# A change to a kernel

A Trainium2 kernel in raw Bass. Each change is traced through the code before it is run; then its result is given, and at the end why.

## The inputs

From the reference program:

~~~python
D_MODEL = 1024
BATCH = 1
SEQ = 256
DEPTH = 1
HEAD_DIM = 64
RWKV_HEADS = D_MODEL // HEAD_DIM
RWKV_WIDTH = RWKV_HEADS * HEAD_DIM
DECAY_LORA = 64
AAA_LORA = 64
GATE_LORA = 160
RWKV_COLS = 3 * RWKV_WIDTH + DECAY_LORA + AAA_LORA + GATE_LORA
GN_EPS = 64e-5
ATTN_PAIRS = ((128, 1), (512, 4), (2048, 16))
ATTN_GROUPS = 3
ATTN_HEADS_PER_GROUP = 4
ATTN_HEADS = ATTN_GROUPS * ATTN_HEADS_PER_GROUP
ATTN_WIDTH = ATTN_HEADS * HEAD_DIM
N_BRANCHES = 2
IN_COLS = RWKV_COLS + 3 * ATTN_WIDTH + N_BRANCHES * D_MODEL
D_FF = 2816
RMS_EPS = 1e-6
NEG_INF = -1e30
DEPTH_2 = 2
CTX_LEN = 256
GRID_W = 64
NORM_EPS = 1e-6
ML_HEADS = 4
ML_DK = 256
ML_DV = 256
ML_W = ML_HEADS * ML_DV
ML_CHUNK = 128
DA_HEADS = 8
DA_DH = 64
DA_DV = 2 * DA_DH
DA_QK_W = DA_HEADS * 2 * DA_DH
DA_V_W = DA_HEADS * DA_DV
Q_BLOCK = 128
ROPE_BASE = 10000.0
FN_GROUPS = 4
FN_GC = 256
FN_W = FN_GROUPS * FN_GC
N_BRANCH = 3
D_FF_2 = -(-8 * D_MODEL // (3 * 256)) * 256
D_IN = sum(IN_SPLITS)
def setup_inputs(seed=0):
    out = dict(first_inputs(seed))
    for name, value in second_inputs(seed + 1).items():
        if name != "x":
            out[name + "_2"] = value
    return out
def setup_inputs(seed=0):
    import zlib
    import numpy as np
    out = dict(_drawn_inputs(seed))
    spreads = {}
    factors = {'b_gate': 4.469,
     'rwkv_w2': 8.0,
     'rwkv_a0': 5.036,
     'rwkv_k_k': 2.939,
     'rwkv_ln_b': 8.0,
     'attn_q_norm': 8.0,
     'attn_k_norm': 8.0,
     'norm_g_2': 5.396,
     'ml_head_g_2': 8.0,
     'da_lam_2': 3.852,
     'da_head_g_2': 8.0,
     'final_g_2': 2.789}
    for name, (base, spread) in spreads.items():
        noise = np.random.default_rng([zlib.crc32(name.encode()), seed]).standard_normal(out[name].shape)
        drawn = base * np.exp(spread * noise) if base else spread * noise
        out[name] = __import__('jax').numpy.asarray(drawn.astype(out[name].dtype))
    for name, factor in factors.items():
        out[name] = (out[name] * factor).astype(out[name].dtype)
    return out
~~~

## The kernel

This version passes the check below. Parts that the changes do not touch are left out, as marked.

~~~python
import math
from contextlib import ExitStack
import concourse.bass as bass
from concourse import mybir
F32 = mybir.dt.float32
ALU = mybir.AluOpType
ACT = mybir.ActivationFunctionType
AX = mybir.AxisListType
P = 128
D = 1024
KT = D // P
T = 256
FF = 2816
FT = FF // P
SLOTS = 3
SLAB = 32 * P
DOWN = FT * P
CHUNK = 16
NCH = T // CHUNK
# ... lines 20 to 22 left out
def stage_list():
    out = []
    def add(name, slabs, done, act, dve, down=False):
        out.append((name, slabs, DOWN if down else SLAB, done, act, dve))
# ... lines 27 to 30 left out
        for half in range(2):
            add(f"{name}_gate{half}", 1, 4, 4, 0)
            add(f"{name}_proj{half}", 1, 4, 0, 4)
    ffn("ffn1")
    for n in ("r", "k", "v"):
# ... lines 36 to 41 stand in the diff
    merge("dil")
    add("mix_out", 2, 4, 0, 4)
# ... lines 44 to 50 stand in the diff
        merge(p + "ml")
        for n in ("q", "k", "v"):
# ... lines 53 to 59 left out
class Stage:
# ... lines 61 to 63 left out
        self.done0, self.act0, self.dve0 = done0, act0, dve0
# ... lines 65 to 67 left out
    def slot(self, j):
        return (self.slab0 + j) % SLOTS
    def landed(self, j, i):
        return ((self.slab0 + j) // SLOTS + 1 + i) * 16
def make_stages():
    st, order = {}, []
# ... lines 74 to 76 left out
        st[name] = s
# ... lines 78 to 83 left out
ST, ORDER = make_stages()
# ... lines 85 to 99 left out
class Tally:
# ... lines 101 to 109 left out
    def wait(self, name, k=1):
        self.n[name] = self.n.get(name, 0) + k
        self.eng.wait_ge(self.sems[name], self.at(name))
    def step(self, ins):
        ins.then_inc(self.sems[self.own], 1)
        self.wait(self.own)
    def out(self, ins, name):
        ins.then_inc(self.sems[name], 1)
        self.wait(name)
    def skip(self, name, k=1):
        self.n[name] = self.n.get(name, 0) + k
    def loop(self, i, per):
        self.i, self.per, self.start = i, per, dict(self.n)
    def end(self, iters):
        for name, per in self.per.items():
            assert self.n.get(name, 0) - self.start.get(name, 0) == per, (name, per, self.n.get(name, 0), self.start.get(name, 0))
            self.n[name] = self.start.get(name, 0) + per * iters
        for name in self.n:
            assert name in self.per or self.n[name] == self.start.get(name, 0), name
        self.i = None
PCOL = {}
def param_columns():
# ... lines 132 to 140 stand in the diff
        n += k
    return n
NPAR = param_columns()
CC = {"ident": 0, "ones": 128, "pair": 256}
# ... lines 145 to 152 stand in the diff
            "landed0", "landed1", "landed2", "loads", "block2_free", "consts2", "out_done",
            "tile_done", "act_out", "dve_out", "silu_ready",
            "act_steps", "dve_steps",
            "squares_ready", "sums_ready", "means_ready", "roots_ready", "h_ready", "x_ready",
            "shift_staged", "shift_done", "lora_ready", "rwkv_in_ready", "rwkv_mid",
# ... lines 158 to 163 stand in the diff
        def sb(name, n):
            return ctx.enter_context(nc.sbuf_tensor(name, [P, n], F32))
# ... lines 166 to 177 stand in the diff
            base = PCOL[name][0]
            return par[:, base + k:base + k + n]
        def tiles(buf, base, n, width):
            return buf[:, base:base + n * width].rearrange("p (k t) -> p k t", k=n)
        def bc(ap, dim, n):
            shape = list(ap.shape)
# ... lines 184 to 186 left out
        X2, H2, G2 = tiles(X, 0, KT, 2 * T), tiles(H, 0, KT, 2 * T), tiles(G, 0, KT, 2 * T)
        HALF = KT * T
        def wtile(st, j, q, n=P):
            base = st.slot(j) * SLAB + q * P
            return ring[:, base:base + n]
        def slot(k):
            return A[:, k * HALF:(k + 1) * HALF]
        def slot3(k):
# ... lines 195 to 201 stand in the diff
        def used_by(slab):
            for st in ORDER:
# ... lines 204 to 224 left out
        ROWS_GI = A[:, 17936:18448]
        ROWS_NCM = A[:, 18448:18960]
# ... lines 227 to 233 stand in the diff
            return (ROWS_GI, ROWS_EM)[n]
        ROWS0 = 16400
# ... lines 236 to 239 left out
        def _(sp):
            sp.dma_start(X1, x_in).then_inc(S["loads"], 16)
            sp.dma_start(par[:, :], par_in).then_inc(S["loads"], 16)
# ... lines 243 to 251 stand in the diff
                        sp.wait_ge(S["tile_done"], used_by(st.slab0 + j - SLOTS) + i * SLOTS * st.done)
                    src = (wide_in, st.wide0) if st.words == SLAB else (down_in, st.down0)
# ... lines 254 to 256 left out
                    sp.dma_start(ring[:, base:base + st.words], view).then_inc(S[f"landed{st.slot(j)}"], 16)
                over_slabs(sp, st.slabs, load, SLOTS)
        @block.tensor
        def _(pe):
            t = Tally(pe, S, None)
            mm = nc.tensor.matmul
# ... lines 263 to 269 stand in the diff
                if st.dve0:
                    pe.wait_ge(S["dve_out"], st.dve0)
            def arrived(st, j, i=0):
                pe.wait_ge(S[f"landed{st.slot(j)}"], st.landed(j, i))
            def project(st, rhs, n, kt=KT, drains=None):
                enter(st)
                def body(j, i):
                    arrived(st, j, i)
                    for c in range(4):
                        if j >= 1:
                            name, pos = drains[c]
                            per = st.act if name == "act_out" else st.dve
                            base = st.act0 if name == "act_out" else st.dve0
                            pe.wait_ge(S[name], base + per * (j - 1) + pos + 1 + i * (SLOTS * per))
                        for k in range(kt):
                            last = matmul(bank[c][:, 0:n], wtile(st, j, c * kt + k), rhs(k), start=k == 0, stop=k == kt - 1)
                        last.then_inc(S["tile_done"], 1)
                over_slabs(pe, st.slabs, body, 1)
            by_act = [("act_out", c) for c in range(4)]
            by_dve = [("dve_out", c) for c in range(4)]
            by_pairs = [("dve_out", c % 2) for c in range(4)]
            def project_tokens(st, lhs, n_tok, width, groups=4):
                enter(st)
                for j in range(st.slabs):
                    arrived(st, j)
                    for q in range(n_tok):
# ... lines 296 to 302 left out
                        last.then_inc(S["tile_done"], 1)
# ... lines 304 to 322 left out
                    last.then_inc(S["tile_done"], 1)
# ... lines 324 to 342 left out
                last.then_inc(S["tile_done"], 1)
# ... lines 344 to 348 left out
            for j in range(KT):
                for c in range(3):
# ... lines 351 to 362 left out
                    last.then_inc(S["tile_done"], 1)
            for _ in range(2):
                t.wait("act_for_pe" if _ == 0 else "dve_for_pe")
# ... lines 366 to 369 left out
            stg = X[:, HALF:HALF + 896].rearrange("p (a c) -> p a c", a=7)
            tok = X[:, HALF + 896:HALF + 1408].rearrange("p (a c) -> p a c", a=4)
            gram = H[:, HALF:HALF + 1024].rearrange("p (g a c) -> p g a c", g=2, a=4)
            ark = H[:, HALF + 1024:HALF + 1280].rearrange("p (g c) -> p g c", g=2)
            mt = H[:, HALF + 1280:HALF + 1536].rearrange("p (g c) -> p g c", g=2)
            q8 = H[:, HALF + 1536:HALF + 1792].rearrange("p (g c) -> p g c", g=2)
            p2 = G[:, HALF:HALF + 512].rearrange("p (g a c) -> p g a c", g=2, a=2)
            p4 = G[:, HALF + 512:HALF + 1024].rearrange("p (g a c) -> p g a c", g=2, a=2)
            wn = G[:, HALF + 1024:HALF + 1408].rearrange("p (a c) -> p a c", a=3)
            vb = C[:, C1_N:C1_N + 1024].rearrange("p (g n) -> p g n", g=2)
# ... lines 380 to 448 stand in the diff
                for c in range(4):
# ... lines 450 to 454 left out
            project(ST["dil_qk"], lambda k: H1[:, k], T, drains=by_act)
            project_tokens(ST["dil_v"], lambda k, q: H1[:, k, q * P:(q + 1) * P], 2, 384)
            for half in range(2):
                if half == 0:
                    t.wait("act_for_pe")
# ... lines 460 to 467 left out
            def dil_scores(h):
                if h >= 2:
                    t.wait("probs_in")
                rows = slice(64 * (h % 2), 64 * (h % 2) + 64)
# ... lines 472 to 504 left out
            pe.wait_ge(S["dve_out"], ST["mix_out"].dve0)
            t.wait("dve_for_pe")
            project(ST["mix_out"], lambda k: G1[:, k], T, drains=by_dve)
            norm_sums(T)
            ffn("ffn2", H1, T)
            pe.wait_ge(S["consts2"], 32)
            for la in range(2):
# ... lines 512 to 519 stand in the diff
                project(ST[p + "ml_q"], lambda k: H2[:, k, 0:nq], nq, drains=by_act)
                project(ST[p + "ml_k"], lambda k: H2[:, k], 2 * T, drains=by_act)
# ... lines 522 to 561 left out
                merge(p + "ml", H2, tiles(A, 0, KT, 2 * T), nq)
# ... lines 563 to 616 left out
                dft_t = tiles(C, C2["dft_t"], 2, 512)
# ... lines 618 to 647 left out
        def _(act):
            t = Tally(act, S, "act_steps")
            af = nc.scalar.activation
            def tiles_of(st, body):
                def one(j, i):
                    for c in range(st.act):
                        act.wait_ge(S["tile_done"], st.done0 + st.done * j + c + 1 + i * (SLOTS * st.done))
                        ins = body(c, j, i)
                        ins.then_inc(S["act_out"], 1)
                        act.wait_ge(S["act_out"], st.act0 + st.act * j + c + 1 + i * (SLOTS * st.act))
                over_slabs(act, st.slabs, one, 0)
# ... lines 659 to 671 left out
                        act.wait_ge(S["tile_done"], st.done0 + 4 * j + c + 1 + i * (4 * SLOTS))
# ... lines 673 to 695 left out
                        act.wait_ge(S["tile_done"], st.done0 + st.done * j + c + 1)
# ... lines 697 to 706 left out
            for q in range(24):
                j, c = q // 3, q % 3
                act.wait_ge(S["tile_done"], st.done0 + q + 1)
# ... lines 710 to 731 left out
            t.out(af(slot(sL), G[:, HALF:2 * HALF], ACT.Exp), "act_for_dve")
# ... lines 733 to 746 stand in the diff
            st = ST["dil_qk"]
            qk = tiles(A, 3072, 12, T)
            act.wait_ge(S["dve_out"], st.dve0)
            for j in range(3):
                for c in range(4):
                    act.wait_ge(S["tile_done"], st.done0 + 4 * j + c + 1)
                    af(qk[:, 4 * j + c], bank[c][:, 0:T], ACT.Copy).then_inc(S["act_out"], 1)
# ... lines 754 to 773 left out
            for la in range(2):
# ... lines 775 to 783 stand in the diff
                qT, kT = tiles(A, 0, KT, 2 * T), tiles(A, 4096, KT, 2 * T)
# ... lines 785 to 810 left out
                act.wait_ge(S["dve_out"], ST[p + "da_q"].dve0)
# ... lines 812 to 853 left out
        def _(dve):
            t = Tally(dve, S, "dve_steps")
            tt, ts, stt = nc.vector.tensor_tensor, nc.vector.tensor_scalar, nc.vector.scalar_tensor_tensor
            mul, add, sub = ALU.mult, ALU.add, ALU.subtract
            def tiles_of(st, body, cs=(0, 1, 2, 3)):
                def one(j, i):
                    for n, c in enumerate(cs):
                        dve.wait_ge(S["tile_done"], st.done0 + st.done * j + c + 1 + i * (SLOTS * st.done))
                        ins = body(n, j, i)
                        ins.then_inc(S["dve_out"], 1)
                        dve.wait_ge(S["dve_out"], st.dve0 + st.dve * j + n + 1 + i * (SLOTS * st.dve))
                over_slabs(dve, st.slabs, one, 0)
# ... lines 866 to 871 left out
            def norm(x, h, width, gain):
                r = rstd(width)
                for k in range(KT):
                    ins = stt(h[:, k], x[:, k, 0:width], pc(gain, k), r, mul, mul)
# ... lines 876 to 885 stand in the diff
                        t.step(stt(h[:, k, cols], x[:, k, cols], g4[:, which, k, s:s + 1], r[:, cols], mul, mul))
                        ins = ts(h[:, k, cols], h[:, k, cols], a3[:, 24 * which + k, s:s + 1], None, add)
                        if k < KT - 1 or s < width // T - 1:
                            t.step(ins)
                t.out(ins, "h_ready")
            silu_count = [0]
            def ffn(name, x, width, gate=None):
# ... lines 893 to 895 left out
                def one(j, i):
                    for c in range(2):
                        dve.wait_ge(S["tile_done"], st.done0 + 4 * j + 2 + c + 1 + i * (4 * SLOTS))
                        dve.wait_ge(S["silu_ready"], base + 2 * j + c + 1 + i * (2 * SLOTS))
                        dst = A[:, bass.ds((2 * j + c) * width + i * (2 * SLOTS * width), width)]
                        tt(dst, tmp[:, c], bank[2 + c][:, 0:width], mul).then_inc(S["dve_out"], 1)
# ... lines 902 to 904 left out
                dve.wait_ge(S["dve_out"], st.dve0)
                for j in range(KT):
                    dve.wait_ge(S["tile_done"], st.done0 + j + 1)
# ... lines 908 to 916 left out
                    ins.then_inc(S["dve_out"], 1)
                    dve.wait_ge(S["dve_out"], st.dve0 + j + 1)
# ... lines 919 to 924 left out
                        dve.wait_ge(S["tile_done"], st.done0 + c + 1)
# ... lines 926 to 932 left out
            def say(name):
                t.out(nc.vector.memset(stat[0:1, 139:140], 0.0), name)
# ... lines 935 to 993 left out
            gram = H[:, HALF:HALF + 1024].rearrange("p (g a c) -> p g a c", g=2, a=4)
            gramf = H[:, HALF:HALF + 1024].rearrange("p (g a) -> p g a", g=2)
            ark = H[:, HALF + 1024:HALF + 1280].rearrange("p (g c) -> p g c", g=2)
            mtf = H[:, HALF + 1280:HALF + 1536]
            mt = mtf.rearrange("p (g c) -> p g c", g=2)
            q8 = H[:, HALF + 1536:HALF + 1792]
            p2 = G[:, HALF:HALF + 512]
            p4 = G[:, HALF + 512:HALF + 1024]
            wn = G[:, HALF + 1024:HALF + 1408]
            vb = C[:, C1_N:C1_N + 1024].rearrange("p (g h n) -> p g h n", g=2, h=8)
            ub = C[:, C1_N + 1024:C1_N + 2048].rearrange("p (g n) -> p g n", g=2)
            state = C[:, C1_N + 2048:C1_N + 2560]
            om = G[:, HALF + 1408:HALF + 1920]
# ... lines 1007 to 1009 left out
            nc.vector.memset(stat[0:1, 139:140], 0.0).then_inc(S["chunk_free"], 1)
# ... lines 1011 to 1019 stand in the diff
                    t.step(tt(ark[:, g], bank[2 + g][:, 0:128], C[:, C1["ark"]:C1["ark"] + 128], mul))
                t.out(tt(mt, gram[:, :, 1], bc(ident, 1, 2), add), "gram_ready")
                t.wait("tok_ready")
                for g in range(2):
                    t.step(tt(vb[:, g], bc(tok_v[:, 64 * g:64 * g + 64], 1, 8), head.rearrange("p (h n) -> p h n", h=8), mul))
                t.wait("pow_psum")
                t.out(copy(p2, bank[5][:, :]), "pow_ready")
# ... lines 1027 to 1057 stand in the diff
            mean, var, root = stat[:, 0:32], stat[:, 64:96], stat[:, 32:64]
            t.step(nc.vector.tensor_reduce(mean, o3, axis=AX.X, op=add))
# ... lines 1060 to 1078 left out
            for j in range(2):
                for q in range(2):
                    dve.wait_ge(S["tile_done"], st.done0 + 2 * j + q + 1)
                    copy(v1[:, q, j * 384:(j + 1) * 384], bank[q][:, 0:384]).then_inc(S["dve_out"], 1)
            dve.wait_ge(S["dve_out"], st.dve_end)
# ... lines 1084 to 1151 left out
            dve.wait_ge(S["consts2"], 32)
            t.step(copy(X2[:, :, T:], H2[:, :, T:]))
            for la in range(2):
# ... lines 1155 to 1163 stand in the diff
                lq = pc(p + "lam", 0, 4).rearrange("p (a b) -> p a b", b=2)
                t.out(tt(lam_in[0:64, :], lq[0:64, :, 0], lq[0:64, :, 1], mul), "dve_for_pe")
                t.wait("act_for_dve")
# ... lines 1167 to 1173 stand in the diff
                gsrc = pc(p + "gate_w", 0, 128).rearrange("p (k n) -> p k n", k=KT)
# ... lines 1175 to 1184 left out
                for d in range(2):
                    fr, ir = slice(64 * d + 32, 64 * d + 36), slice(64 * d, 64 * d + 4)
                    def seq(ap, s, d=d):
                        lo = T * s
                        cols = ap[:, lo:lo + T]
                        return cols if d == 0 else cols[:, ::-1]
                    end = (2 * T - 1) if d == 0 else T
# ... lines 1192 to 1212 left out
                def num_out(h, d):
                    for q in range(qtiles):
# ... lines 1215 to 1220 left out
                        dst = y2[:, q, h * 256:(h + 1) * 256]
# ... lines 1222 to 1225 left out
                for h in range(4):
                    t.wait("scores")
# ... lines 1228 to 1234 stand in the diff
                            if s < 3:
                                t.step(ins)
# ... lines 1237 to 1319 left out
                for j in range(2):
                    st = ST[p + "out"]
                    for c in range(4):
                        dve.wait_ge(S["tile_done"], st.done0 + 4 * j + c + 1)
# ... lines 1324 to 1327 left out
                            if s < nq // T - 1:
                                t.step(ins)
# ... lines 1330 to 1336 stand in the diff
            norm(X2, H1, T, "final_g")
            say("dve_for_act")
def constants():
# ... lines 1340 to 1344 left out
    idx = np.arange(P)
# ... lines 1346 to 1357 left out
    for g, (win, dil) in enumerate(((128, 1), (512, 4), (2048, 16))):
        span = win // dil
        for q in range(2):
            d = (q * P + idx)[:, None] - np.arange(T)[None, :]
# ... lines 1362 to 1396 stand in the diff
    f = np.float32
    wide, down = [], []
# ... lines 1399 to 1407 left out
    def stationary(w):
        for n0 in range(0, w.shape[1], 512):
            put(cols(w, n0, n0 + 512))
    def moving(w, width):
        for n0 in range(0, w.shape[1], width):
            put(w[:, n0:n0 + width].reshape(KT, P, width).transpose(1, 0, 2))
# ... lines 1414 to 1419 left out
        for half in range(2):
# ... lines 1421 to 1425 left out
    for n in range(3):
        stationary(w[:, n * D:(n + 1) * D])
    put(cols(np.concatenate([w[:, 3072:3360], np.zeros((D, 96), f)], axis=1), 0, 384))
# ... lines 1429 to 1434 stand in the diff
    moving(w[:, 3360 + 1536:gate0], 384)
    merge(w[:, gate0 + D:gate0 + 2 * D], g["w_proj_attn"][0])
    stationary(g["w_out"][0])
# ... lines 1438 to 1444 stand in the diff
        moving(w[:, 2 * D:3 * D], 512)
        stationary(w[:, 3 * D:4 * D])
# ... lines 1447 to 1456 left out
    par = np.zeros((P, NPAR), f)
    def column(name, v):
        n0, n = PCOL[name]
        v = v.reshape(-1)
        if v.size % P:
            v = np.concatenate([v, np.zeros(P - v.size % P, f)])
        par[:, n0:n0 + n] = v.reshape(-1, P).T
    for name, key in (("ffn1_norm", "ffn1_norm"), ("mix_norm", "mix_norm"), ("b_gate", "b_gate"), ("mu", "rwkv_mu"), ("w0", "rwkv_w0"),
# ... lines 1465 to 1477 stand in the diff
        n0 = PCOL[f"l{la}_gate_b"][0]
# ... lines 1479 to 1506 left out
~~~

## The check

Each version is built for the chip and then run in the instruction-level simulator with its race detector on. The run must end, and the outputs must be finite and agree with the reference within bounds. A version can fail by a data race, a semaphore race, a deadlock, NaN or inf, wrong values, a read of memory that it has not written, or a refusal by the build. The simulator fills memory that was never written with NaN and refuses most reads of bytes that still belong to an earlier tile. The race detector takes semaphore waits and drains, with what follows from them, as order. Queue order serves between TensorE's matmuls and transposes, except in the row-tile case below; on another engine it does not order a compute instruction's write after an earlier compute instruction's read, whatever the distance. It also counts as data races, when nothing orders them, two engines on one PSUM bank and 32-partition quadrant, reads included; two matmuls from different row tiles of one tiling mode into one bank and quadrant; and two Pool instructions in which different Q7 cores both read or both write the same 16 partitions, the cores being counted from each operand's start partition. A wait on an engine's compute instruction covers its earlier compute instructions. Most reads of SBUF or PSUM bytes last written under another tensor's name are refused, padding included.

## Change 1, to the kernel above

~~~diff
--- before.py
+++ after.py
@@ -36,6 +36,7 @@
         add("rwkv_" + n, 2, 4, 4, 0)
     add("rwkv_lora_in", 1, 3, 3, 0)
     add("rwkv_lora_out", 1, 24, 24, 0)
+    add("ada", 24, 1, 0, 0)
     merge("rwkv")
     add("dil_qk", 3, 4, 4, 0)
     add("dil_v", 2, 2, 0, 2)
@@ -44,7 +45,6 @@
     ffn("ffn2")
     for la in range(2):
         p = f"l{la}_"
-        add(p + "ada", 12, 4, 0, 4)
         for n in ("q", "k", "v"):
             add(p + "ml_" + n, 2, 4, 4, 0)
         add(p + "ml_o", 2, 4, 4, 0)
@@ -132,9 +132,9 @@
     n = 0
     spec = [("ffn1_norm", 8), ("mix_norm", 8), ("b_gate", 16), ("mu", 27), ("w0", 8), ("a0", 8), ("k_k", 8), ("k_a", 8),
             ("r_k", 8), ("ln_w", 8), ("ln_b", 8), ("q_norm", 1), ("k_norm", 1), ("ffn2_norm", 8), ("final_g", 8),
-            ("c", 16)]
+            ("c", 16), ("b_ada", 96)]
     for la in range(2):
-        spec += [(f"l{la}_b_ada", 48), (f"l{la}_norm_g", 16), (f"l{la}_ml_g", 8), (f"l{la}_da_g", 8),
+        spec += [(f"l{la}_norm_g", 16), (f"l{la}_ml_g", 8), (f"l{la}_da_g", 8),
                  (f"l{la}_gate_b", 1), (f"l{la}_lam", 4), (f"l{la}_gate_w", 128)]
     for name, k in spec:
         PCOL[name] = (n, k)
@@ -145,8 +145,9 @@
 C_COMMON = 384
 C1 = {"gram": 0, "ark": 512, "head": 640, "reset": 1152, "dil": 1408}
 C1_N = 1408 + 1536
-C2 = {"ml": 0, "dft_t": 4096, "dft_c": 5120, "cos": 6144, "sin": 6400, "perm": 6656}
-C2_N = 6784
+C2 = {"ml": 0, "dft_t": 1792, "dft_c": 2816, "cos": 3840, "sin": 4096, "perm": 4352}
+C2_N = 4480
+CHUNK_WORDS = 2560
 def program(nc, x_in, ctx_in, wide_in, down_in, par_in, const_in, const1_in, const2_in, out, dbg=None):
     with ExitStack() as ctx:
         sem_names = [
@@ -158,6 +159,7 @@
             "pe_for_act", "pe_for_dve", "act_for_pe", "act_for_dve", "dve_for_pe", "dve_for_act",
             "chunk_staged", "tok_psum", "tok_ready", "gram_psum", "gram_ready", "pow_psum", "pow_ready",
             "scan_psum", "u_ready", "o_psum", "s_ready", "chunk_free",
+            "cond_ready", "ada_rows", "ada_psum", "ada_free",
             "scores", "probs_in", "probs", "pt_psum", "pt_ready", "pv_psum", "pv_out", "weights_out",
         ]
         S = {n: ctx.enter_context(nc.semaphore(n)) for n in sem_names}
@@ -166,12 +168,15 @@
         ring = sb("weights", SLOTS * SLAB)
         par = sb("params", NPAR)
         com = sb("common", C_COMMON)
-        C = sb("masks", C2_N)
+        C = sb("masks", max(C2_N, C1_N + CHUNK_WORDS))
         X = sb("x_T", KT * 2 * T)
         H = sb("h_T", KT * 2 * T)
         G = sb("merged_T", KT * 2 * T)
         A = sb("arena", 20480)
         small = sb("small", 400)
+        ada_all = sb("modulation", 2 * 96)
+        ada_row = sb("modulation_row", 512)
+        cond = sb("conditions", 16)
         bank = [ctx.enter_context(nc.psum_tensor(f"bank{b}", [P, 512], F32)) for b in range(8)]
         ident, ones, pair = com[:, 0:128], com[:, 128:256], com[:, 256:384]
         def pc(name, k=0, n=1):
@@ -195,7 +200,6 @@
             return slot(k).rearrange("p (k t) -> p k t", k=KT)
         sR, sA, sB, sK, sBH, sKH, sV, sL, sAA, sG = range(10)
         dec = small[:, 0:128]
-        ada = small[:, 128:224]
         gs = small[:, 224:256]
         lam = small[:, 256:260]
         stat = small[:, 260:400]
@@ -227,7 +231,7 @@
         ROWS_EM = A[:, 18960:19472]
         ROWS_1 = A[:, 19472:19984]
         ML_COLS = A[:, 19984:20048].rearrange("p (n c d h) -> p n c d h", n=2, c=4, d=2)
-        small_c = small[:, 0:16].rearrange("p (k s) -> p k s", k=KT)
+        small_c = cond[:, :].rearrange("p (k s) -> p k s", k=KT)
         lam_in = small[:, 16:18]
         Y_ML = 12304
         def rows_gi_em(n):
@@ -243,9 +247,9 @@
             sp.dma_start(com[:, :], const_in).then_inc(S["loads"], 16)
             sp.dma_start(C[:, 0:C1_N], const1_in).then_inc(S["loads"], 16)
             for n, st in enumerate(ORDER):
-                if st.name == "l0_ada":
+                if st.name == "l0_ml_q":
                     sp.wait_ge(S["block2_free"], 1)
-                    sp.dma_start(C[:, :], const2_in).then_inc(S["consts2"], 16)
+                    sp.dma_start(C[:, 0:C2_N], const2_in).then_inc(S["consts2"], 16)
                     sp.dma_start(H2[:, :, T:], ctx_in).then_inc(S["consts2"], 16)
                 def load(j, i, st=st):
                     if st.slab0 + j >= SLOTS:
@@ -263,7 +267,7 @@
             def matmul(out, lhsT, rhs, start=True, stop=True):
                 return mm(out, lhsT, rhs, start=start, stop=stop, skip_group_check=True)
             def transpose(out, in_):
-                return matmul(out, in_, ident[0:in_.shape[0], 0:in_.shape[0]])
+                return nc.tensor.transpose(out, in_, ident[0:in_.shape[0], 0:in_.shape[0]])
             def enter(st):
                 if st.act0:
                     pe.wait_ge(S["act_out"], st.act0)
@@ -380,69 +384,102 @@
             ub = C[:, C1_N + 1024:C1_N + 2048].rearrange("p (g n) -> p g n", g=2)
             state = C[:, C1_N + 2048:C1_N + 2560]
             t.wait("rwkv_in_ready")
-            with pe.Fori(0, NCH) as i:
-                t.loop(i, {"chunk_staged": 1, "tok_ready": 1, "gram_ready": 1, "pow_ready": 7, "u_ready": 1, "s_ready": 1})
-                t.wait("chunk_staged")
-                for n, a in enumerate((1, 4, 5, 6)):
-                    last = transpose(bank[4][:, n * P:(n + 1) * P], stg[:, a])
-                last.then_inc(S["tok_psum"], 1)
-                for g in range(2):
-                    lo = 64 * g
-                    rows = slice(lo, lo + 64)
-                    matmul(bank[g][:, 0:256], stg[rows, 2], X[rows, HALF:HALF + 256])
-                    matmul(bank[g][:, 256:512], stg[rows, 1], X[rows, HALF + 256:HALF + 512])
-                    last = matmul(bank[2 + g][:, 0:128], stg[rows, 3], stg[rows, 0])
-                last.then_inc(S["gram_psum"], 1)
-                t.wait("gram_ready")
-                for g in range(2):
-                    matmul(bank[5][:, g * 256:g * 256 + 128], gram[:, g, 2], gram[:, g, 1])
-                    last = matmul(bank[5][:, g * 256 + 128:g * 256 + 256], gram[:, g, 1], gram[:, g, 2])
-                last.then_inc(S["pow_psum"], 1)
-                t.wait("pow_ready")
-                for g in range(2):
-                    last = matmul(bank[6][:, g * P:(g + 1) * P], p2[:, g, 1], mt[:, g])
-                last.then_inc(S["pow_psum"], 1)
-                for g in range(2):
-                    matmul(bank[7][:, g * 256:g * 256 + 128], p2[:, g, 1], p2[:, g, 0])
-                    last = matmul(bank[7][:, g * 256 + 128:g * 256 + 256], p2[:, g, 0], p2[:, g, 1])
-                last.then_inc(S["pow_psum"], 1)
-                t.wait("pow_ready", 2)
-                for g in range(2):
-                    last = matmul(bank[6][:, g * P:(g + 1) * P], p4[:, g, 1], mt[:, g])
-                last.then_inc(S["pow_psum"], 1)
-                for g in range(2):
-                    last = matmul(bank[5][:, g * P:(g + 1) * P], p4[:, g, 0], p4[:, g, 1])
-                last.then_inc(S["pow_psum"], 1)
-                t.wait("pow_ready", 2)
-                for g in range(2):
-                    last = matmul(bank[6][:, g * P:(g + 1) * P], q8[:, g], mt[:, g])
-                last.then_inc(S["pow_psum"], 1)
-                t.wait("pow_ready")
-                t.wait("tok_ready")
-                for g in range(2):
-                    matmul(bank[7][64 * g:64 * g + 64, 0:P], tok[:, 0, 64 * g:64 * g + 64], mt[:, g])
-                for g in range(2):
-                    last = matmul(bank[7][:, (1 + g) * P:(2 + g) * P], gram[:, g, 3], mt[:, g])
-                last.then_inc(S["pow_psum"], 1)
-                t.wait("pow_ready")
-                for g in range(2):
-                    rows = slice(64 * g, 64 * g + 64)
-                    matmul(bank[g][:, :], wn[rows, 0], state[rows, :], stop=False)
-                    last = matmul(bank[g][:, :], wn[:, 1 + g], vb[:, g], start=False)
-                last.then_inc(S["scan_psum"], 1)
-                for g in range(2):
-                    rows = slice(64 * g, 64 * g + 64)
-                    matmul(bank[2 + g][:, :], stg[rows, 0], state[rows, :], stop=False)
-                    matmul(bank[2 + g][:, :], ark[:, g], vb[:, g], start=False, stop=False)
-                t.wait("u_ready")
-                for g in range(2):
-                    rows = slice(64 * g, 64 * g + 64)
-                    matmul(bank[4][rows, :], tok[:, 1, rows], ub[:, g], stop=False)
-                    matmul(bank[4][rows, :], tok[:, 2, rows], vb[:, g], start=False)
-                    last = matmul(bank[2 + g][:, :], gram[:, g, 0], ub[:, g], start=False)
-                last.then_inc(S["o_psum"], 1)
-                t.wait("s_ready")
-            t.end(NCH)
+            ada_st = ST["ada"]
+            def ada_products(j, i, k0):
+                if k0 == 0:
+                    arrived(ada_st, j, i)
+                    t.wait("ada_free")
+                for k in (k0, k0 + 1):
+                    last = matmul(bank[7][0:2, :], small_c[:, k], ring[:, ada_st.slot(j) * SLAB + k * 512:ada_st.slot(j) * SLAB + (k + 1) * 512],
+                                  start=k == 0, stop=k == KT - 1)
+                if k0 == KT - 2:
+                    last.then_inc(S["tile_done"], 1)
+            def ada_columns():
+                t.wait("ada_rows")
+                for c in range(4):
+                    last = matmul(bank[7][:, 2 * c:2 * c + 2], ada_row[0:2, c * P:(c + 1) * P], ident[0:2, 0:2])
+                last.then_inc(S["ada_psum"], 1)
+            def meanwhile(point, i):
+                for j, first in enumerate((0, 5, 10)):
+                    if point == first + 5:
+                        ada_columns()
+                for j, first in enumerate((0, 5, 10)):
+                    if first <= point < first + 4:
+                        ada_products(j, i, 2 * (point - first))
+            pe.wait_ge(S["cond_ready"], 1)
+            with pe.Fori(0, NCH // 2) as i:
+                t.loop(i, {"chunk_staged": 2, "tok_ready": 2, "gram_ready": 2, "pow_ready": 14, "u_ready": 2, "s_ready": 2,
+                           "ada_free": 3, "ada_rows": 3})
+                for half in range(2):
+                    t.wait("chunk_staged")
+                    for n, a in enumerate((1, 4, 5, 6)):
+                        last = transpose(bank[4][:, n * P:(n + 1) * P], stg[:, a])
+                    last.then_inc(S["tok_psum"], 1)
+                    for g in range(2):
+                        lo = 64 * g
+                        rows = slice(lo, lo + 64)
+                        matmul(bank[g][:, 0:256], stg[rows, 2], X[rows, HALF:HALF + 256])
+                        matmul(bank[g][:, 256:512], stg[rows, 1], X[rows, HALF + 256:HALF + 512])
+                        last = matmul(bank[2 + g][:, 0:128], stg[rows, 3], stg[rows, 0])
+                    last.then_inc(S["gram_psum"], 1)
+                    meanwhile(8 * half + 0, i)
+                    t.wait("gram_ready")
+                    for g in range(2):
+                        matmul(bank[5][:, g * 256:g * 256 + 128], gram[:, g, 2], gram[:, g, 1])
+                        last = matmul(bank[5][:, g * 256 + 128:g * 256 + 256], gram[:, g, 1], gram[:, g, 2])
+                    last.then_inc(S["pow_psum"], 1)
+                    meanwhile(8 * half + 1, i)
+                    t.wait("pow_ready")
+                    for g in range(2):
+                        last = matmul(bank[6][:, g * P:(g + 1) * P], p2[:, g, 1], mt[:, g])
+                    last.then_inc(S["pow_psum"], 1)
+                    for g in range(2):
+                        matmul(bank[5][:, g * 256:g * 256 + 128], p2[:, g, 1], p2[:, g, 0])
+                        last = matmul(bank[5][:, g * 256 + 128:g * 256 + 256], p2[:, g, 0], p2[:, g, 1])
+                    last.then_inc(S["pow_psum"], 1)
+                    meanwhile(8 * half + 2, i)
+                    t.wait("pow_ready", 2)
+                    for g in range(2):
+                        last = matmul(bank[6][:, g * P:(g + 1) * P], p4[:, g, 1], mt[:, g])
+                    last.then_inc(S["pow_psum"], 1)
+                    t.wait("tok_ready")
+                    for g in range(2):
+                        last = matmul(bank[4][:, g * P:(g + 1) * P], p4[:, g, 0], p4[:, g, 1])
+                    last.then_inc(S["pow_psum"], 1)
+                    meanwhile(8 * half + 3, i)
+                    t.wait("pow_ready", 2)
+                    for g in range(2):
+                        last = matmul(bank[6][:, g * P:(g + 1) * P], q8[:, g], mt[:, g])
+                    last.then_inc(S["pow_psum"], 1)
+                    meanwhile(8 * half + 4, i)
+                    t.wait("pow_ready")
+                    for g in range(2):
+                        matmul(bank[5][64 * g:64 * g + 64, 0:P], tok[:, 0, 64 * g:64 * g + 64], mt[:, g])
+                    for g in range(2):
+                        last = matmul(bank[5][:, (1 + g) * P:(2 + g) * P], gram[:, g, 3], mt[:, g])
+                    last.then_inc(S["pow_psum"], 1)
+                    meanwhile(8 * half + 5, i)
+                    t.wait("pow_ready")
+                    for g in range(2):
+                        rows = slice(64 * g, 64 * g + 64)
+                        matmul(bank[g][:, :], wn[rows, 0], state[rows, :], stop=False)
+                        last = matmul(bank[g][:, :], wn[:, 1 + g], vb[:, g], start=False)
+                    last.then_inc(S["scan_psum"], 1)
+                    for g in range(2):
+                        rows = slice(64 * g, 64 * g + 64)
+                        matmul(bank[2 + g][:, :], stg[rows, 0], state[rows, :], stop=False)
+                        matmul(bank[2 + g][:, :], ark[:, g], vb[:, g], start=False, stop=False)
+                    meanwhile(8 * half + 6, i)
+                    t.wait("u_ready")
+                    for g in range(2):
+                        rows = slice(64 * g, 64 * g + 64)
+                        matmul(bank[4][rows, :], tok[:, 1, rows], ub[:, g], stop=False)
+                        matmul(bank[4][rows, :], tok[:, 2, rows], vb[:, g], start=False)
+                        last = matmul(bank[2 + g][:, :], gram[:, g, 0], ub[:, g], start=False)
+                    last.then_inc(S["o_psum"], 1)
+                    meanwhile(8 * half + 7, i)
+                    t.wait("s_ready")
+            t.end(NCH // 2)
             t.wait("dve_for_pe")
             o_tok = slot(sL).rearrange("p (c f) -> p c f", c=NCH)
             for b in range(4):
@@ -512,8 +549,6 @@
                 nq = 2 * T if la == 0 else T
                 p = f"l{la}_"
                 qtiles = nq // P
-                t.wait("act_for_pe")
-                project(ST[p + "ada"], lambda k: small_c[:, k], 2, drains=by_dve)
                 t.wait("dve_for_pe")
                 matmul(bank[5][:, 0:2], ones[0:64, :], lam_in[0:64, :]).then_inc(S["pe_for_act"], 1)
                 norm_sums(2 * T)
@@ -733,14 +768,22 @@
             stg = X[:, HALF:HALF + 896]
             tok = X[:, HALF + 896:HALF + 1408]
             q7 = A[:, 0:7 * HALF].rearrange("p (a t) -> p a t", a=7 * KT)
+            t.out(af(cond[:, :], pc("c", 0, 16), ACT.Silu), "cond_ready")
             t.wait("rwkv_in_ready")
-            with act.Fori(0, NCH) as i:
-                t.loop(i, {"chunk_free": 1, "chunk_staged": 1, "tok_psum": 1, "tok_ready": 1})
+            ada_st = ST["ada"]
+            def ada_out_row(j, i):
+                act.wait_ge(S["tile_done"], ada_st.done0 + j + 1 + i * SLOTS)
+                t.out(af(ada_row[0:2, :], bank[7][0:2, :], ACT.Copy), "ada_rows")
+            with act.Fori(0, NCH // 2) as i:
+              t.loop(i, {"chunk_free": 2, "chunk_staged": 2, "tok_psum": 2, "tok_ready": 2, "ada_rows": 3})
+              for half in range(2):
                 t.wait("chunk_free")
-                t.out(af(stg.rearrange("p (a t) -> p a t", a=7 * KT), q7[:, :, bass.ds(i * CHUNK, CHUNK)], ACT.Copy), "chunk_staged")
+                t.out(af(stg.rearrange("p (a t) -> p a t", a=7 * KT), q7[:, :, bass.ds(i * (2 * CHUNK) + half * CHUNK, CHUNK)], ACT.Copy), "chunk_staged")
                 t.wait("tok_psum")
                 t.out(af(tok, bank[4][:, :], ACT.Copy), "tok_ready")
-            t.end(NCH)
+                for j in ((0,), (1, 2))[half]:
+                    ada_out_row(j, i)
+            t.end(NCH // 2)
             t.wait("dve_for_act")
             t.out(af(stat[:, 32:64], stat[:, 64:96], ACT.Sqrt), "act_for_dve")
             merge("rwkv", T, bias=("b_gate", 0), gates_at=sA * HALF)
@@ -775,9 +818,6 @@
                 nq = 2 * T if la == 0 else T
                 qtiles = nq // P
                 p = f"l{la}_"
-                if la == 0:
-                    act.wait_ge(S["dve_out"], ST[p + "ada"].dve0)
-                t.out(af(small[:, 0:16], pc("c", 0, 16), ACT.Silu), "act_for_pe")
                 t.wait("pe_for_act")
                 t.out(af(lam[:, 0:2], bank[5][:, 0:2], ACT.Exp), "act_for_dve")
                 norm(X2, 2 * T)
@@ -876,10 +916,10 @@
                     if k < KT - 1:
                         t.step(ins)
                 t.out(ins, "h_ready")
-            def norm_mod(x, h, width, which):
+            def norm_mod(x, h, width, which, la):
                 r = rstd(width)
                 g4 = gs.rearrange("p (w k s) -> p w k s", w=2, k=KT)
-                a3 = ada.rearrange("p (k s) -> p k s", s=2)
+                a3 = ada_all[:, la * 96:(la + 1) * 96].rearrange("p (k s) -> p k s", s=2)
                 for k in range(KT):
                     for s in range(width // T):
                         cols = slice(s * T, (s + 1) * T)
@@ -1011,9 +1051,16 @@
             dve.wait_ge(S["chunk_free"], 1)
             say("rwkv_in_ready")
             copy = nc.vector.tensor_copy
-            with dve.Fori(0, NCH) as i:
-                t.loop(i, {"gram_psum": 1, "gram_ready": 1, "tok_ready": 1, "pow_psum": 7, "pow_ready": 7, "scan_psum": 1,
-                           "u_ready": 1, "o_psum": 1, "s_ready": 1, "chunk_free": 1, "dve_steps": 14})
+            def ada_add(j, i):
+                t.wait("ada_psum")
+                dst = ada_all[:, bass.ds(8 * j + i * (8 * SLOTS), 8)].rearrange("p (c s) -> p c s", s=2)
+                bias = par[:, bass.ds(PCOL["b_ada"][0] + 4 * j + i * (4 * SLOTS), 4)].unsqueeze(2).to_broadcast([P, 4, 2])
+                t.out(tt(dst, bank[7][:, 0:8].rearrange("p (c s) -> p c s", s=2), bias, add), "ada_free")
+            say("ada_free")
+            with dve.Fori(0, NCH // 2) as i:
+              t.loop(i, {"gram_psum": 2, "gram_ready": 2, "tok_ready": 2, "pow_psum": 14, "pow_ready": 14, "scan_psum": 2,
+                         "u_ready": 2, "o_psum": 2, "s_ready": 2, "chunk_free": 2, "dve_steps": 28, "ada_psum": 3, "ada_free": 3})
+              for half in range(2):
                 t.wait("gram_psum")
                 for g in range(2):
                     t.step(tt(gramf[:, g], bank[g][:, :], C[:, C1["gram"]:C1["gram"] + 512], mul))
@@ -1027,31 +1074,36 @@
                 t.wait("pow_psum")
                 t.out(tt(mtf, mtf, bank[6][:, 0:256], add), "pow_ready")
                 t.wait("pow_psum")
-                t.out(copy(p4, bank[7][:, :]), "pow_ready")
+                t.out(copy(p4, bank[5][:, :]), "pow_ready")
+                if half == 1:
+                    ada_add(1, i)
                 t.wait("pow_psum")
                 t.out(tt(mtf, mtf, bank[6][:, 0:256], add), "pow_ready")
                 t.wait("pow_psum")
-                t.out(copy(q8, bank[5][:, 0:256]), "pow_ready")
+                t.out(copy(q8, bank[4][:, 0:256]), "pow_ready")
                 t.wait("pow_psum")
                 t.out(tt(mtf, mtf, bank[6][:, 0:256], add), "pow_ready")
                 t.wait("pow_psum")
-                t.out(copy(wn, bank[7][:, 0:384]), "pow_ready")
+                t.out(copy(wn, bank[5][:, 0:384]), "pow_ready")
+                if half == 0:
+                    ada_add(0, i)
                 t.wait("scan_psum")
                 t.step(tt(ub[:, 0], bank[0][:, :], head, mul))
                 t.out(tt(ub[:, 1], bank[1][:, :], head, mul), "u_ready")
                 s3 = state.rearrange("p (h n) -> p h n", h=8)
                 t.wait("o_psum")
-                t.step(tt(s3, s3, dec.rearrange("p (k c) -> p k c", k=KT)[:, :, bass.ds(i, 1)].to_broadcast([P, 8, 64]), mul))
+                t.step(tt(s3, s3, dec.rearrange("p (k c) -> p k c", k=KT)[:, :, bass.ds(i * 2 + half, 1)].to_broadcast([P, 8, 64]), mul))
                 t.step(tt(state, state, bank[4][:, :], add))
                 for g in range(2):
                     t.step(tt(om, bank[2 + g][:, :], head, mul))
-                    t.step(nc.vector.tensor_reduce(slot(sL)[:, bass.ds(i * P + g * 64, 64)], om.rearrange("p (h n) -> p n h", h=8),
+                    t.step(nc.vector.tensor_reduce(slot(sL)[:, bass.ds(i * (2 * P) + half * P + g * 64, 64)], om.rearrange("p (h n) -> p n h", h=8),
                                                    axis=AX.X, op=add))
                 t.step(copy(stat[0:1, 138:139], stat[0:1, 139:140]))
                 t.out(copy(stat[0:1, 138:139], stat[0:1, 139:140]), "s_ready")
                 t.out(copy(stat[0:1, 138:139], stat[0:1, 139:140]), "chunk_free")
-            t.skip("chunk_free", 1) if False else None
-            t.end(NCH)
+                if half == 1:
+                    ada_add(2, i)
+            t.end(NCH // 2)
             o3 = slot(sL).rearrange("p (u n) -> p u n", n=64)
             sq = slot(sBH)
             sq3 = sq.rearrange("p (u n) -> p u n", n=64)
@@ -1155,9 +1207,7 @@
                 nq = 2 * T if la == 0 else T
                 qtiles = nq // P
                 p = f"l{la}_"
-                a3 = ada.rearrange("p (k s) -> p k s", s=2)
-                tiles_of(ST[p + "ada"], lambda c, j, i: ts(ada[:, bass.ds(8 * j + 2 * c + i * (8 * SLOTS), 2)], bank[c][:, 0:2],
-                                                          par[:, bass.ds(PCOL[p + "b_ada"][0] + 4 * j + c + i * (4 * SLOTS), 1)], None, add))
+                a3 = ada_all[:, la * 96:(la + 1) * 96].rearrange("p (k s) -> p k s", s=2)
                 g4 = gs.rearrange("p (w k s) -> p w k s", w=2, k=KT)
                 for w in range(2):
                     t.step(stt(g4[:, w], a3[:, 24 * w + 8:24 * w + 16], 1.0, bc(pc(p + "norm_g", 8 * w, 8), 2, 2), add, mul))
@@ -1167,7 +1217,7 @@
                 t.step(tt(lam[:, 2:3], lam[:, 1:2], lam[:, 0:1], sub))
                 t.step(ts(lam[:, 2:3], lam[:, 2:3], -LAM_INIT[la], None, add))
                 say("x_ready")
-                norm_mod(X2, H2, 2 * T, 0)
+                norm_mod(X2, H2, 2 * T, 0, la)
                 say("dve_for_act")
                 gw = tiles(G, 0, KT, P)
                 t.step(nc.vector.memset(G[:, 0:KT * P], 0.0))
@@ -1228,7 +1278,7 @@
                     for d in range(2):
                         at = G[:, d * 2048:(d + 1) * 2048].rearrange("p (s q) -> p s q", s=4)
                         for s in range(4):
-                            mask = C[:, C2["ml"] + (4 * d + s) * 512:C2["ml"] + (4 * d + s) * 512 + nq]
+                            mask = C[:, C2["ml"] + 896 * d + 384 - s * P:C2["ml"] + 896 * d + 384 - s * P + nq]
                             t.out(stt(at[:, s, 0:nq], bank[d][:, 0:nq], ML_COLS[:, 0, s, d, h:h + 1], mask, add, ALU.min), "dve_for_act")
                             t.wait("act_for_dve")
                             ins = tt(at[:, s, 0:nq], at[:, s, 0:nq], bank[4 + s][:, 0:nq], mul)
@@ -1330,7 +1380,7 @@
                         ins.then_inc(S["dve_out"], 1)
                         dve.wait_ge(S["dve_out"], st.dve0 + 4 * j + c + 1)
                 say("x_ready")
-                norm_mod(X2, H2, nq, 1)
+                norm_mod(X2, H2, nq, 1, la)
                 ffn(p + "ffn", X2, nq, gate=lambda k, s: a3[:, 40 + k, s:s + 1])
                 if la == 1:
                     say("x_ready")
@@ -1362,35 +1412,31 @@
             ok = (d >= 0) & (d % dil == 0) & (d // dil <= span)
             c1[:, 1408 + g * 512 + q * T:1408 + g * 512 + (q + 1) * T] = np.where(ok, 0.0, -1e30)
     c2 = np.zeros((P, C2_N), f)
-    tok = np.arange(2 * T)
+    r0, c0 = idx[:, None], idx[None, :]
+    t0, d0 = C2["dft_t"], C2["dft_c"]
     for d in range(2):
-        for s in range(4):
-            key = s * P + idx
-            key_ctx = (key >= T)[:, None]
-            q_ctx = (tok >= T)[None, :]
-            order = (key[:, None] <= tok[None, :]) if d == 0 else (key[:, None] >= tok[None, :])
-            ok = np.where(key_ctx == q_ctx, order, key_ctx & ~q_ctx)
-            c2[:, (4 * d + s) * 512:(4 * d + s + 1) * 512] = np.where(ok, 0.0, -1e30)
+        ok = (r0 <= c0) if d == 0 else (r0 >= c0)
+        c2[:, d * 896 + 384:d * 896 + 512] = np.where(ok, 0.0, -1e30)
     n = np.arange(T)
     ang = 2 * np.pi * ((n[:, None] * n[None, :]) % T) / T
     cos, sin = np.cos(ang) / 16.0, np.sin(ang) / 16.0
     for k in range(2):
-        c2[:, 4096 + k * 512:4096 + k * 512 + 256] = cos[k * P:(k + 1) * P]
-        c2[:, 4096 + k * 512 + 256:4096 + (k + 1) * 512] = sin[k * P:(k + 1) * P]
-        c2[:, 5120 + k * 256:5120 + (k + 1) * 256] = cos[k * P:(k + 1) * P]
-        c2[:, 5632 + k * 256:5632 + (k + 1) * 256] = -sin[k * P:(k + 1) * P]
+        c2[:, t0 + k * 512:t0 + k * 512 + 256] = cos[k * P:(k + 1) * P]
+        c2[:, t0 + k * 512 + 256:t0 + (k + 1) * 512] = sin[k * P:(k + 1) * P]
+        c2[:, d0 + k * 256:d0 + (k + 1) * 256] = cos[k * P:(k + 1) * P]
+        c2[:, d0 + 512 + k * 256:d0 + 512 + (k + 1) * 256] = -sin[k * P:(k + 1) * P]
     nf = 16
     inv = (f(10000.0) ** (-np.arange(nf, dtype=f) / f(nf))).astype(f)
     rr = np.repeat(np.arange(T // 64, dtype=f), 64)
     cc = np.tile(np.arange(64, dtype=f), T // 64)
     a = np.concatenate([rr[:, None] * inv, cc[:, None] * inv], axis=-1)
-    c2[:, 6144:6400] = np.cos(a).T[idx % 32]
-    c2[:, 6400:6656] = np.sin(a).T[idx % 32]
+    c2[:, C2["cos"]:C2["cos"] + T] = np.cos(a).T[idx % 32]
+    c2[:, C2["sin"]:C2["sin"] + T] = np.sin(a).T[idx % 32]
     for m in range(P):
         if m % 64 < 32:
-            c2[m + 32, 6656 + m] = -1.0
+            c2[m + 32, C2["perm"] + m] = -1.0
         else:
-            c2[m - 32, 6656 + m] = 1.0
+            c2[m - 32, C2["perm"] + m] = 1.0
     return common, c1, c2
 def layout(inputs):
     import numpy as np
@@ -1429,6 +1475,8 @@
     wa2 = np.concatenate([g["rwkv_w2"][0], g["rwkv_a2"][0]], axis=0)
     g2 = g["rwkv_g2"][0]
     put(np.concatenate([wa2, g2[0:P], np.concatenate([g2[P:], np.zeros((96, D), f)], axis=0)], axis=1))
+    for la in range(2):
+        moving(g["w_ada_2"][la], 512)
     gate0 = 3360 + 3 * 768
     merge(w[:, gate0:gate0 + D], g["w_proj_rwkv"][0])
     stationary(w[:, 3360:3360 + 1536])
@@ -1438,7 +1486,6 @@
     ffn(g["ffn2_w_in"][0], g["ffn2_w_out"][0])
     for la in range(2):
         w = g["w_in_2"][la]
-        stationary(g["w_ada_2"][la])
         o = 4112
         stationary(w[:, 0:D])
         stationary(w[:, D:2 * D])
@@ -1465,13 +1512,13 @@
                       ("a0", "rwkv_a0"), ("k_k", "rwkv_k_k"), ("k_a", "rwkv_k_a"), ("r_k", "rwkv_r_k"), ("ln_w", "rwkv_ln_w"),
                       ("ln_b", "rwkv_ln_b"), ("ffn2_norm", "ffn2_norm"), ("final_g", "final_g_2")):
         column(name, g[key])
+    column("b_ada", g["b_ada_2"])
     column("q_norm", np.concatenate([g["attn_q_norm"][0]] * 2))
     column("k_norm", np.concatenate([g["attn_k_norm"][0]] * 2))
     n0 = PCOL["c"][0]
     par[:, n0:n0 + 16:2] = g["c_2"][0].reshape(KT, P).T
     par[:, n0 + 1:n0 + 16:2] = g["c_ctx_2"].reshape(KT, P).T
     for la in range(2):
-        column(f"l{la}_b_ada", g["b_ada_2"][la])
         column(f"l{la}_norm_g", g["norm_g_2"][la])
         column(f"l{la}_ml_g", g["ml_head_g_2"][la])
         column(f"l{la}_da_g", g["da_head_g_2"][la])
~~~

### Trace

1. The hunks in order.
 - Stages: one `ada` stage (24 slabs, 1 done each) before `merge("rwkv")`; both `l{la}_ada` stages go.
 - `PCOL`: one `b_ada` of 96 columns.
 - `C2`: mask area 4096 to 1792 words; `C` sized by a maximum.
 - Four semaphores; tensors `ada_all`, `ada_row`, `cond`.
 - SP: `consts2` trigger moves to `l0_ml_q`.
 - `transpose` becomes `nc.tensor.transpose`.
 - PE scan: two chunks per trip, bank 7 work moves to banks 5 and 4, ada matmuls are interleaved in bank 7.
 - ACT and DVE scans: same halving, row copy, bias add.
 - Block 2: ada projection and Silu removed; sliding `ml` mask; new constants and layout.

2. Space and columns. `C` shrinks from 6784 to max(4480, 2944+2560) = 5504 words. `ada_all`, `ada_row` and `cond` add 192+512+16 = 720, so the net is 560 words less. `CHUNK_WORDS` = 1024+1024+512 covers `vb`, `ub` and `state`. `b_ada` of 96 replaces two of 48.

3. Layout. `moving(g["w_ada_2"][la], 512)` gives 12 slabs per layer of [128, 8·512] = 4096 words, equal to `SLAB`. It stands after the lora_out `put` and before `merge`, the stage order. Slab m is read as `k * 512`. The products give [2, 512]. The four column matmuls have K=2 against `ident[0:2, 0:2]` and give [128, 2] each, at columns 2c. The destination `8*j + i*24` is 0, 8, 16 in trip 0 and 168, 176, 184 in trip 7, ending at 192. Bias columns `4*j + 12*i` end at 96. Layer 1 starts at slab 12, word 96, as `la * 96` reads it.

4. Does the bank 7 cycle deadlock? DVE says `ada_free` = 1 before the loop. Trip 0: PE products j=0 at points 0 to 3 (wait 1); `tile_done` rises at point 3. ACT, after its half-0 `tok` copy, copies the row, `ada_rows` = 1. Point 5 waits for it, issues columns, `ada_psum` = 1, then j=1 products wait `ada_free` 2. The seventh `pow_psum` was issued before point 5, so DVE passes the `wn` copy and reaches `ada_add(0)`. No cycle.

5. The second half. Products j=1 end at point 8; ACT's half-1 `tok_psum` is issued before that. Point 10 waits `ada_rows` 2, then `ada_free` 3, which `ada_add(1)` gives after the `p4` copy; the third `pow_psum` stands before point 10. Products j=2 end at point 13, ACT copies, point 15 issues the columns, and `ada_add(2)` ends the DVE half. The next trip starts at `ada_free` 4. Trip 7 ends at 25. The tallies of 3 agree on all three engines.

6. Could bank 7 or `ada_row` race? Columns overwrite the bank only after `ada_rows`, so ACT's read is complete. Products j+1 follow `ada_free`, so DVE's read is complete. ACT rewrites `ada_row` after `tile_done` of j+1, which PE issues after columns j, and the Trainium skill's TensorE page has matmuls complete in program order. No other matmul uses bank 7 inside the loop, so the accumulation opened by `start=k == 0` is not cleared midway; the skill's PSUM page makes such clearing per bank and quadrant. The question closes.

7. The moved banks. The `p2` squares write bank 5 after the first `pow_ready` (the `p2` copy out of bank 5). The `p4` square writes bank 4 after the moved `tok_ready`, so ACT has emptied it. `q8` leaves bank 4 by the fifth `pow_ready`, before the state products. `wn` products write bank 5 after `p4` left it. PE's waits sum to 1+2+2+1+1 = 7 a chunk, 14 a trip. Next transposes follow `s_ready`. No overlap remains.

8. Ring. `landed(j, i)` adds 16 per trip per slot; `tile_done` has stride `SLOTS * st.done` = 3. ACT waits `done0 + j + 1 + 3i`, the same count. `used_by` and `over_slabs` are left out, but their arguments fit 24 slabs over three slots.

9. Trip indices. Staging uses `32*i + 16*half`, decay `2*i + half`, output `256*i + 128*half`; at i=7, half=1 these are 240, 15 and 1920, the old last trip. `dve_steps` is 28.

10. First reads. `cond` is written by ACT and signalled by `cond_ready` before the loop. `ada_row` rows 0:2 are written before the K=2 matmul reads them. `ada_all` is written and read by DVE. The bias is a broadcast SBUF operand beside one PSUM operand, which is legal on VectorE. The fp32 transpose writes fp32, as the skill allows.

11. Removed waits in block 2. PE no longer enters `ada`; its first write, bank 5 columns 0:2, waits `dve_for_pe`. DVE signals that after its earlier drains. ACT waits `pe_for_act` before `lam`. `act_for_pe` loses one increment and one wait per layer, on both sides. `consts2` still follows `block2_free` and PE and DVE still wait for 32.

12. The masks. The old table held -1e30 for every disallowed pair. The new one is zero except for 128 columns at offset 384 of each 896. For d=0, s=1 the slice starts at 256: queries 0:128 get 0.0, 128:256 the triangle. The old rule masked queries 0:128 there. For s=0, queries 256:512 were masked as well and now read 0.0. Does that reach an output?

13. DVE forms min(`bank[d]` + column, 0) and multiplies, for all four s, so dead blocks now hold finite nonzero values instead of exponentials of -1e30. Live blocks are right: diagonal ones get the triangle, full ones zero, including context keys s=2,3 for queries below 256. For s=3 the slice is 0:512, in range.

14. Whether a dead block is used depends on the PE accumulation over s and on how weights are summed, within the left-out lines. The printed lines decide it neither way. A zero fill on both sides fits only a consumer that takes live blocks alone, since context keys lie left of the triangle; the diff leaves those consumers unchanged.

15. Weighing. The scan rewrite closes on every count traced. The riskiest new access there is PE's product into bank 7 while DVE may still read the columns; `t.wait("ada_free")` closes it. What remains open is the dead mask blocks, which would show as finite wrong values if consumed. The forecast leans to a pass, with wrong values as the main alternative.

Verdict before the run: it passes the check (chance of passing: 66 in 100).

### Result

The version passed the check.

## Why change 1 passed

A near version failed with a data race:

~~~text
PsumBankConflict: PSUM bank conflict (core 0): DVE READ(bank6) and the earlier PE WRITE(bank6) both use PSUM bank 6, partitions 0-31, and nothing orders them: the earlier instruction is PE instruction #830 and engine DVE is only synchronized with PE instructions through #828.
Prior Instruction I-1326 :  PE Matmult out=[dt.float32@bank6_set+384:[[512, 128], [1, 128]]] in=[dt.float32@merged_T_set+2944:[[4096, 128], [1, 128]], dt.float32@merged_T_set+2816:[[4096, 128], [1, 128]]] start_tensor_calc=True stop_tensor_calc=True tile_size=(128, 128) tile_position=(0, 0)  update:S[pow_psum]++1
[cut]
~~~

From that version to this one:

~~~diff
--- before.py
+++ after.py
@@ -443,6 +443,7 @@
                         last = matmul(bank[6][:, g * P:(g + 1) * P], p4[:, g, 1], mt[:, g])
                     last.then_inc(S["pow_psum"], 1)
+                    t.wait("tok_ready")
                     for g in range(2):
-                        last = matmul(bank[6][:, 256 + g * P:256 + (g + 1) * P], p4[:, g, 0], p4[:, g, 1])
+                        last = matmul(bank[4][:, g * P:(g + 1) * P], p4[:, g, 0], p4[:, g, 1])
                     last.then_inc(S["pow_psum"], 1)
                     meanwhile(8 * half + 3, i)
@@ -453,5 +454,4 @@
                     meanwhile(8 * half + 4, i)
                     t.wait("pow_ready")
-                    t.wait("tok_ready")
                     for g in range(2):
                         matmul(bank[5][64 * g:64 * g + 64, 0:P], tok[:, 0, 64 * g:64 * g + 64], mt[:, g])
@@ -1081,5 +1081,5 @@
                 t.out(tt(mtf, mtf, bank[6][:, 0:256], add), "pow_ready")
                 t.wait("pow_psum")
-                t.out(copy(q8, bank[6][:, 256:512]), "pow_ready")
+                t.out(copy(q8, bank[4][:, 0:256]), "pow_ready")
                 t.wait("pow_psum")
                 t.out(tt(mtf, mtf, bank[6][:, 0:256], add), "pow_ready")
~~~

The easiest place to break was the p4 square, which needs a PSUM bank that DVE is not reading. PE issues `p4[:, g, 1], mt[:, g]` into bank 6 and increments `pow_psum`, then issues the square with no DVE wait between. That increment lets DVE run `tt(mtf, mtf, bank[6][:, 0:256], add)`, likely the unnamed read.

In the near version the square also went to bank 6, at columns 256 to 512. The message shows PE #830 writing `bank6_set+384` from `merged_T_set+2944` and `+2816`. These are `p4[:, 1, 1]` and `p4[:, 1, 0]`, since p4 starts at 2048 + 512 = 2560. DVE was ordered only through #828. Disjoint columns do not help: the message and the Trainium skill's PSUM page both forbid two engines on one bank and 32-partition quadrant together.

Here the square writes `bank[4][:, g * P:(g + 1) * P]`, and DVE copies `q8` from bank 4 after its own `pow_psum`. Bank 4 holds the transposes that ACT copies to `tok`, so `t.wait("tok_ready")` now stands before the square. The state products reuse bank 4 only after the fifth `pow_ready`.

On a chip. No chip run of this version is shown, and a pass in the simulator leaves that open.

The trace in hindsight. Step 7 decided it: the square writes bank 4 "after the moved `tok_ready`", and q8 leaves it "by the fifth `pow_ready`". The recount agrees: p2, mtf, p4, mtf, q8 is the fifth. It did not spell out the bank 6 overlap that the near version met. Step 1 misstates one detail: bank 7's work moves to bank 5 alone, and it is the p4 square, formerly in bank 5, that moves to bank 4. 

Steps 8 and 14 rested on left-out lines, and step 14's reading of the zero fill was a guess. The pass settles the doubt of steps 12 to 14 for the check: the dead mask blocks drive no output beyond its bounds.

To carry over. When PSUM scratch is moved between banks, check for each new write which engine may still be reading any column of that bank and quadrant, and which wait orders that read before the write.
